# A change to a kernel

A Trainium2 kernel in Tile for eight cores. Each change is traced through the code before it is run; then its result is given, and at the end why.

## The inputs

From the reference program:

~~~python
D_MODEL = 1024
BATCH = 1
SEQ = 256
DEPTH = 1
HEAD_DIM = 64
MOBA_HEADS = 8
SB_HEADS = 8
MOBA_WIDTH = MOBA_HEADS * HEAD_DIM
SB_WIDTH = SB_HEADS * HEAD_DIM
MOBA_BLOCK = 256
MOBA_TOPK = 3
MOBA_Q_CHUNK = 16
SB_Q_BLOCK = 128
MEM_TOKENS = 256
X_HEADS = 4
X_HEAD_DIM = 128
X_WIDTH = X_HEADS * X_HEAD_DIM
D_FF = 4 * D_MODEL
IN_COLS = 3 * MOBA_WIDTH + 3 * SB_WIDTH + 2 * D_MODEL
RMS_EPS = 1e-6
NEG = -1e30
kernel_name = "hybrid_moba_stickbreak_gated_block"
_drawn_inputs = setup_float32
def setup_float32(seed: int = 0) -> dict:
    key = jax.random.key(0)
    ks = jax.random.split(key, 20)
    def w(k, shape, fan_in):
        return jax.random.normal(k, shape, jnp.float32) * (fan_in ** -0.5)
    def gain(k, shape):
        return 1.0 + 0.02 * jax.random.normal(k, shape, jnp.float32)
    L = DEPTH
    return {
        "x": jax.random.normal(ks[0], (BATCH, SEQ, D_MODEL), jnp.float32),
        "mem": jax.random.normal(ks[1], (BATCH, MEM_TOKENS, D_MODEL), jnp.float32),
        "g_mix": gain(ks[2], (L, D_MODEL)),
        "w_in": w(ks[3], (L, D_MODEL, IN_COLS), D_MODEL),
        "w_br_moba": w(ks[4], (L, MOBA_WIDTH, D_MODEL), MOBA_WIDTH),
        "w_br_sb": w(ks[5], (L, SB_WIDTH, D_MODEL), SB_WIDTH),
        "w_out": w(ks[6], (L, D_MODEL, D_MODEL), D_MODEL),
        "g_cross": gain(ks[7], (L, D_MODEL)),
        "g_mem": gain(ks[8], (L, D_MODEL)),
        "w_xq": w(ks[9], (L, D_MODEL, X_WIDTH), D_MODEL),
        "w_xkv": w(ks[10], (L, D_MODEL, 2 * X_WIDTH), D_MODEL),
        "w_xo": w(ks[11], (L, X_WIDTH, D_MODEL), X_WIDTH),
        "g_mlp": gain(ks[12], (L, D_MODEL)),
        "w_up": w(ks[13], (L, D_MODEL, D_FF), D_MODEL),
        "w_down": w(ks[14], (L, D_FF, D_MODEL), D_FF),
        "g_final": gain(ks[15], (D_MODEL,)),
    }
def setup_float32(seed=0):
    import zlib
    import numpy as np
    out = dict(_drawn_inputs(seed))
    spreads = {}
    factors = {'g_mix': 5.273, 'g_cross': 8.0, 'g_mem': 8.0, 'g_mlp': 9.989, 'g_final': 8.056}
    for name, (base, spread) in spreads.items():
        noise = np.random.default_rng([zlib.crc32(name.encode()), seed]).standard_normal(out[name].shape)
        drawn = base * np.exp(spread * noise) if base else spread * noise
        out[name] = __import__('jax').numpy.asarray(drawn.astype(out[name].dtype))
    for name, factor in factors.items():
        out[name] = (out[name] * factor).astype(out[name].dtype)
    return out
def setup_inputs():
    return {k: jnp.asarray(v).astype(jnp.bfloat16) for k, v in setup_float32(0).items()}
~~~

## The kernel

This version passes the check below.

~~~python
from concourse import mybir, bass
from concourse import masks
from concourse.libnrt import PhysicalAddress, get_dma_mask_from_physical, logical_to_physical_core_id
BF = mybir.dt.bfloat16
F16 = mybir.dt.float16
F32 = mybir.dt.float32
ACT = mybir.ActivationFunctionType
OP = mybir.AluOpType
AX = mybir.AxisListType
ALL8 = ("core_a", "core_b", "hbm")
GROUPS = [list(range(8))]
EPS = 1e-6
def input_shard_spec():
    return {
        "w_br_moba": (None, None, ALL8),
        "w_br_sb": (None, None, ALL8),
        "w_out": (None, ALL8, None),
        "w_xkv": (None, None, ALL8),
        "w_up": (None, None, ALL8),
        "w_down": (None, ALL8, None),
    }
def kernel(tc, ins, outs):
    nc = tc.nc
    out = outs[0]
    x_d, mem_d, w_in = ins["x"][0], ins["mem"][0], ins["w_in"][0]
    w_qkv = w_in[:, 0:3072].rearrange("(p k) (t j h c) -> p k t j h c", k=8, t=2, j=3, h=8)
    w_gate = w_in[:, 3072:5120].rearrange("(p k) (t s c) -> p k t s c", k=8, t=2, s=8)
    with tc.manual_schedule(), tc.sbuf_pool(name="sb", bufs=1) as sb, tc.psum_pool(name="ps", bufs=7) as psp, tc.psum_pool(name="pw", bufs=1) as pwp:
        def T(name, shape, dt):
            return sb.tile(shape, dt, name=name)
        def PS(name, shape, dt=F32):
            return psp.tile(shape, dt, name=name, tag="ps")
        e0 = T("e0", [128, 8, 256], F16)
        e1 = [T("e1a", [128, 8, 128], F16), T("e1b", [128, 8, 128], F16)]
        e2 = [T("e2a", [128, 8, 128], F16), T("e2b", [128, 8, 128], F16)]
        e4 = [T("e4a", [128, 8, 128], BF), T("e4b", [128, 8, 128], BF)]
        e5 = [T("e5a", [128, 8, 128], BF), T("e5b", [128, 8, 64], BF), T("e5c", [128, 8, 64], BF)]
        e6 = e0[:].bitcast(BF)
        shared = [t[:] for t in [e0] + e1 + e2 + e4 + e5]
        with tc.collective(replica_groups=GROUPS, shared_outs=shared, sems=14) as cc:
            sem = cc.sems
            def gather(i, dst, src):
                n = cc.remote_dma_broadcast_einops(dst[:], src, remote_sem=sem[i], repeat="R p f -> S p R f")
                cc.wait_inc(sem[i], n, acquire=[dst[:]])
            def alltoall(i, dst, src):
                n = cc.remote_dma_broadcast_einops(dst[:], src, remote_sem=sem[i], rearrange="R p S f -> S p R f")
                cc.wait_inc(sem[i], n, acquire=[dst[:]])
            def after(dma, inst):
                tc.add_manual_dep(dma.ins, inst.ins.name, mybir.DependencyInfo(mybir.DependencyClass.Sync, mybir.DependencyReason.DATA))
            x_t = T("x_t", [128, 2, 1024], BF)
            xv = x_d.rearrange("(t p) d -> p t d", p=128)
            pid_s = nc.sync.partition_id()
            nc.scalar.dma_start(out=x_t[:, 0], in_=xv[:, 0])
            nc.scalar.dma_start(out=x_t[:, 1], in_=xv[:, 1])
            gmix = T("gmix", [128, 8], BF)
            nc.scalar.dma_start(out=gmix[:], in_=ins["g_mix"][0].rearrange("(p k) -> p k", k=8))
            nc.scalar.preload_act_table_set("natural_log_exp_and_others")
            wqk = [None, None]
            for t in (1, 0):
                wqk[t] = T("wqk%d" % t, [128, 8, 2, 64], BF)
                for j in range(2):
                    nc.sync.dma_start(out=wqk[t][:, :, j], in_=w_qkv[:, :, t, j, bass.ds(pid_s, 1), :].rearrange("p k a c -> p k (a c)"))
            wv = T("wv", [128, 8, 2, 64], BF)
            for t in (1, 0):
                nc.sync.dma_start(out=wv[:, :, t], in_=w_qkv[:, :, t, 2, bass.ds(pid_s, 1), :].rearrange("p k a c -> p k (a c)"))
            wg = T("wg", [128, 8, 2, 128], BF)
            for t in range(2):
                nc.sync.dma_start(out=wg[:, :, t], in_=w_gate[:, :, t, bass.ds(pid_s, 1), :].rearrange("p k a c -> p k (a c)"))
            mem_t = T("mem_t", [128, 2, 1024], BF)
            nc.sync.dma_start(out=mem_t[:, 0], in_=mem_d[0:128, :])
            wbr = T("wbr", [128, 8, 128], BF)
            nc.sync.dma_start(out=wbr[0:64], in_=ins["w_br_moba"][0].rearrange("(s d) c -> d s c", d=64))
            nc.sync.dma_start(out=wbr[64:128], in_=ins["w_br_sb"][0].rearrange("(s d) c -> d s c", d=64))
            nc.sync.dma_start(out=mem_t[:, 1], in_=mem_d[128:256, :])
            gmem = T("gmem", [128, 8], BF)
            nc.sync.dma_start(out=gmem[:], in_=ins["g_mem"][0].rearrange("(p k) -> p k", k=8))
            glr = T("glr", [16, 128], BF)
            nc.sync.dma_start(out=glr[0:8], in_=ins["g_cross"][0].rearrange("(k p) -> k p", p=128))
            nc.sync.dma_start(out=glr[8:16], in_=ins["g_mlp"][0].rearrange("(k p) -> k p", p=128))
            nones = T("nones", [128, 128], BF)
            nc.vector.memset(nones[:], -1.0)
            wz = T("wz", [128, 512], BF)
            nc.vector.memset(wz[:], 0.0)
            idb = T("idb", [128, 128], BF)
            masks.make_identity(nc, idb[:])
            id2 = T("id2", [128, 2, 256], BF)
            nc.vector.memset(id2[:], 0.0)
            ones_f = T("ones_f", [128, 128], F32)
            nc.vector.memset(ones_f[:], 1.0)
            ones_m = T("ones_m", [128, 128], BF)
            nc.vector.memset(ones_m[:], 1.0 / 1024)
            ones_h = T("ones_h", [128, 128], F16)
            nc.vector.memset(ones_h[:], 1.0)
            ss3 = T("ss3", [128, 2], F32)
            nc.vector.memset(ss3[:], 0.0)
            epst = T("epst", [128, 1], F32)
            nc.vector.memset(epst[:], EPS)
            ngm = T("ngm", [128, 128], BF)
            nc.vector.memset(ngm[:], 0.0)
            slopes = T("slopes", [128, 8], F32)
            for h in range(8):
                nc.vector.memset(slopes[:, h:h + 1], 2.0 ** (-(h + 1)))
            nsuf = T("nsuf", [128, 128], BF)
            nc.gpsimd.affine_select(out=nsuf[:], in_=nones[:], pattern=[[-1, 128]], compare_op=OP.is_ge, fill=0.0, base=0, channel_multiplier=1)
            nc.gpsimd.affine_select(out=ngm[:], in_=ngm[:], pattern=[[1, 128]], compare_op=OP.is_gt, fill=-1e30, base=0, channel_multiplier=-1)
            ali = T("ali", [128, 384], F32)
            nc.gpsimd.iota(ali[:, 0:128], pattern=[[1, 128]], base=0, channel_multiplier=-1, allow_small_or_imprecise_dtypes=True)
            nc.gpsimd.iota(ali[:, 128:384], pattern=[[1, 256]], base=-128, channel_multiplier=-1, allow_small_or_imprecise_dtypes=True)
            nc.gpsimd.affine_select(out=ali[:, 0:128], in_=ali[:, 0:128], pattern=[[-1, 128]], compare_op=OP.is_ge, fill=-1e32, base=0, channel_multiplier=1)
            nc.gpsimd.affine_select(out=ali[:, 128:384], in_=ali[:, 128:384], pattern=[[-1, 256]], compare_op=OP.is_ge, fill=-1e32, base=128, channel_multiplier=1)
            pid_p = nc.gpsimd.partition_id()
            gmem_f = T("gmem_f", [128, 8], F32)
            slope = T("slope", [128, 1], F32)
            nc.gpsimd.tensor_copy(slope[:], slopes[:, bass.ds(pid_p, 1)])
            ali_b = T("ali_b", [128, 384], BF)
            nc.gpsimd.tensor_scalar(ali_b[:], ali[:], slope[:], None, op0=OP.mult)
            sel = T("sel", [128, 2, 32], BF)
            nc.gpsimd.tensor_copy(id2[:, 0, 0:128], idb[:])
            nc.gpsimd.tensor_copy(id2[:, 1, 128:256], idb[:])
            nc.gpsimd.tensor_copy(sel[:], id2[:, :, bass.ds(pid_p * 32, 32)])
            warm = pwp.tile([128, 512], F32, name="warm", tag="pw")
            def keep_warm(n):
                for _ in range(n):
                    nc.tensor.matmul(warm[:], nones[:], wz[:], start=True, stop=True)
            keep_warm(5)
            idf = T("idf", [128, 128], F32)
            nc.vector.tensor_copy(idf[:], idb[:])
            idh = T("idh", [128, 128], F16)
            nc.vector.tensor_copy(idh[:], idb[:])
            gmix_f = T("gmix_f", [128, 8], F32)
            junk = T("junk", [128, 1024], F32)
            xss = T("xss", [128, 2], F32)
            rstd = T("rstd", [128, 2], F32)
            junk2 = T("junk2", [128, 1024], BF)
            nc.vector.scalar_tensor_tensor(junk2[:], x_t[:, 0], 1.0 / 1024, x_t[:, 0], OP.mult, OP.mult, accum_out=xss[:, 0:1])
            nc.vector.tensor_copy(gmix_f[:], gmix[:])
            nc.scalar.activation(junk[:], x_t[:, 1], ACT.Square, scale=1.0 / 32, accum_out=xss[:, 1:2])
            xg = T("xg", [128, 8, 256], F16)
            pts = [PS("pt", [128, 2, 256], BF) for _ in range(4)]
            for t in range(2):
                for k in range(8):
                    nc.tensor.transpose(pts[k // 2][:, k % 2, t * 128:t * 128 + 128], x_t[:, t, k::8], idb[:])
            diag = T("diag", [128, 2, 128], F32)
            def evac_x(k):
                if k >= 6:
                    nc.scalar.activation(xg[:, k], pts[k // 2][:, k % 2], ACT.Copy, scale=gmix_f[:, k:k + 1])
                else:
                    nc.vector.tensor_scalar(xg[:, k], pts[k // 2][:, k % 2], gmix_f[:, k:k + 1], None, op0=OP.mult)
            nc.scalar.activation(rstd[:], xss[:], ACT.Ln, bias=epst[:])
            nc.scalar.activation(rstd[:], rstd[:], ACT.Exp, scale=-0.5)
            for k in (0, 1, 2, 3, 6, 7):
                evac_x(k)
            for t in range(2):
                nc.vector.tensor_scalar(diag[:, t], idf[:], rstd[:, t:t + 1], None, op0=OP.mult)
            for k in (4, 5):
                evac_x(k)
            keep_warm(1)
            zps = PS("zps", [128, 384])
            nc.tensor.matmul(zps[:, 0:128], idb[:], ngm[:], start=True, stop=True)
            nc.tensor.matmul(zps[:, 256:384], idb[:], ngm[:], start=False, stop=True, skip_group_check=True)
            rps = PS("rps", [128, 256])
            qkp = {}
            def qk_mm(t, ks, first):
                for k in ks:
                    nc.tensor.matmul(qkp[t][:], wqk[t][:, k].rearrange("p j c -> p (j c)"), xg[:, k], start=(first and k == ks[0]), stop=(k == 5))
            qkp[1] = PS("qkp", [128, 256])
            qk_mm(1, (0, 1, 2), True)
            for t in range(2):
                nc.tensor.matmul(rps[:, t * 128:t * 128 + 128], ones_f[:], diag[:, t], start=True, stop=True)
            qk_mm(1, (3, 6, 7, 4, 5), False)
            rbc = T("rbc", [128, 256], F32)
            nc.scalar.copy(rbc[:], rps[:])
            qTs = [T("qTa", [128, 256], F32), T("qTb", [128, 256], F16)]
            kTs = [T("kTa", [128, 256], F32), T("kTb", [128, 256], F16)]
            for t in (1, 0):
                if t == 0:
                    qkp[t] = PS("qkp", [128, 256])
                    qk_mm(0, (0, 1, 2, 3, 6, 7, 4, 5), True)
                r0 = 64 * t
                nc.vector.scalar_tensor_tensor(qTs[t][r0:r0 + 64], qkp[t][0:64], 0.125, rbc[0:64], OP.mult, OP.mult)
                nc.vector.tensor_tensor(kTs[t][r0:r0 + 64], qkp[t][64:128], rbc[64:128], op=OP.mult)
            sps = [PS("sps", [128, 128]), PS("sps", [128, 256])]
            nc.tensor.matmul(sps[1][:], idb[:], ali_b[:, 128:384], start=True, stop=True)
            nc.tensor.matmul(sps[0][:], idb[:], ali_b[:, 0:128], start=True, stop=True)
            nc.tensor.matmul(zps[:, 0:256], kTs[1][64:128, 0:128], qTs[1][64:128, :], start=False, stop=True, skip_group_check=True)
            nc.tensor.matmul(zps[:, 256:384], kTs[1][64:128, 128:256], qTs[1][64:128, 128:256], start=False, stop=True, skip_group_check=True)
            vps = [PS("vps", [128, 128]) for _ in range(2)]
            def v_mm(t):
                for k in range(8):
                    nc.tensor.matmul(vps[t][:], xg[:, k, t * 128:t * 128 + 128], wv[:, k].rearrange("p t c -> p (t c)"), start=(k == 0), stop=(k == 7))
            v_mm(0)
            nc.tensor.matmul(sps[1][:], qTs[0][0:64, 128:256], kTs[0][0:64, :], start=False, stop=True, skip_group_check=True)
            nc.tensor.matmul(sps[0][:], qTs[0][0:64, 0:128], kTs[0][0:64, 0:128], start=False, stop=True, skip_group_check=True)
            az = T("az", [128, 384], F32)
            l_t = T("l_t", [128, 384], F16)
            r_hi = T("r_hi", [128, 384], BF)
            r_lo = T("r_lo", [128, 384], BF)
            nmx = T("nmx", [128, 2], F32)
            prc = T("prc", [128, 2], F32)
            psum_ = T("psum_", [128, 2], F32)
            p_t = T("p_t", [128, 384], F16)
            a_t = T("a_t", [128, 384], F16)
            v_t = T("v_t", [128, 2, 128], F16)
            tsl = (slice(0, 128), slice(128, 384))
            def suffix(lh, lo, rh):
                nc.tensor.matmul(zps[:, 0:384], lh[:], rh[:], start=False, stop=True, skip_group_check=True)
                nc.tensor.matmul(zps[:, 128:256], lo[:], rh[:, 256:384], start=False, stop=True, skip_group_check=True)
            def gate_mm(t, ks):
                for k in ks:
                    nc.tensor.matmul(gps[t][:], wg[:, k, t], xg[:, k], start=(k == 0), stop=(k == 7))
            r_f = T("r_f", [128, 384], F32)
            nc.scalar.activation(az[:], zps[:], ACT.Abs)
            nc.vector.tensor_scalar(r_f[:], zps[:], 0.0, None, op0=OP.max)
            nc.scalar.activation(az[:], az[:], ACT.Exp, scale=-1.0)
            nc.scalar.activation(l_t[:], az[:], ACT.Ln, bias=1.0)
            nc.vector.tensor_copy(r_hi[:], r_f[:])
            for t in (1, 0):
                nc.vector.tensor_reduce(nmx[:, t:t + 1], sps[t][:], axis=AX.X, op=OP.max, negate=True)
            nc.vector.tensor_tensor(r_lo[:], r_f[:], r_hi[:], op=OP.subtract)
            gps = [PS("gps", [128, 256]), PS("gps", [128, 256])]
            v_mm(1)
            suffix(nsuf, nones, r_hi)
            suffix(nsuf, nones, l_t)
            suffix(nsuf, nones, r_lo)
            nc.scalar.activation(v_t[:, 0], vps[0][:], ACT.Copy, scale=rstd[:, 0:1])
            for t in (1, 0):
                nc.scalar.activation(p_t[:, tsl[t]], sps[t][:], ACT.Exp, bias=nmx[:, t:t + 1], accum_out=psum_[:, t:t + 1])
                nc.vector.reciprocal(prc[:, t:t + 1], psum_[:, t:t + 1])
                nc.vector.tensor_scalar(p_t[:, tsl[t]], p_t[:, tsl[t]], prc[:, t:t + 1], None, op0=OP.mult)
            nc.scalar.activation(v_t[:, 1], vps[1][:], ACT.Copy, scale=rstd[:, 1:2])
            nc.scalar.activation(a_t[:], zps[:], ACT.Exp)
            nc.scalar.preload_act_table_set("sigmoid_and_others")
            ptp = [PS("ptp", [128, 128], F16), PS("ptp", [128, 256], F16)]
            pT = T("pT", [128, 384], F16)
            for i in range(2):
                nc.tensor.transpose(ptp[1][:, 128 * i:128 * i + 128], p_t[:, 128 + 128 * i:256 + 128 * i], idh[:])
            nc.vector.tensor_copy(pT[:, 128:384], ptp[1][:])
            gate_mm(0, range(0, 4))
            nc.tensor.transpose(ptp[0][:], p_t[:, 0:128], idh[:])
            nc.vector.tensor_copy(pT[:, 0:128], ptp[0][:])
            gate_mm(0, range(4, 6))
            gt = T("gt", [128, 2, 256], F32)
            def gate_act(t):
                nc.vector.tensor_tensor(gt[:, t], gps[t][:], rbc[:], op=OP.mult)
                nc.scalar.activation(gt[:, t], gt[:, t], ACT.Sigmoid)
            ops = [PS("ops", [128, 128]) for _ in range(2)]
            o_t = [T("o_ta", [128, 128], F16), T("o_tb", [128, 128], F16)]
            for h in range(2):
                for r0, src in ((64, a_t), (0, pT)):
                    nc.tensor.matmul(ops[h][r0:r0 + 64, :], v_t[:, 0, r0:r0 + 64], src[:, 128 * h:128 * h + 128], start=True, stop=(h == 0), tile_position=(0, r0))
                    if h == 1:
                        nc.tensor.matmul(ops[h][r0:r0 + 64, :], v_t[:, 1, r0:r0 + 64], src[:, 256:384], start=False, stop=True, tile_position=(0, r0))
                i_o = nc.vector.tensor_copy(o_t[h][:], ops[h][:])
                gather(1 + h, e1[h], o_t[h][:])
            nc.gpsimd.tensor_copy(gmem_f[:], gmem[:])
            wo = T("wo", [128, 1024], BF)
            after(nc.sync.dma_start(out=wo[:], in_=ins["w_out"][0]), i_o)
            wxkv = T("wxkv", [128, 8, 128], BF)
            nc.sync.dma_start(out=wxkv[:], in_=ins["w_xkv"][0].rearrange("(p k) c -> p k c", k=8))
            wxq = T("wxq", [128, 8, 512], BF)
            wxq_d = ins["w_xq"][0].rearrange("(k p) c -> p k c", p=128)
            for i in range(3):
                nc.sync.dma_start(out=wxq[:, 2 * i:2 * i + 2], in_=wxq_d[:, 2 * i:2 * i + 2])
            mss = T("mss", [128, 2], F32)
            mrs = T("mrs", [128, 2], F32)
            mg = T("mg", [128, 8, 256], F16)
            mps = [None] * 4
            gate_mm(0, range(6, 8))
            nc.scalar.activation(junk[:], mem_t[:, 0], ACT.Square, accum_out=mss[:, 0:1])
            gate_act(0)
            gate_mm(1, range(8))
            def mem_tr(t):
                for i in (2 * t, 2 * t + 1):
                    mps[i] = PS("mps", [128, 2, 256], BF)
                    for k in range(2):
                        for u in range(2):
                            nc.tensor.transpose(mps[i][:, k, u * 128:u * 128 + 128], mem_t[:, u, 2 * i + k::8], idb[:])
            def evac_mem(k, eng):
                if eng is nc.vector:
                    nc.vector.tensor_scalar(mg[:, k], mps[k // 2][:, k % 2], gmem_f[:, k:k + 1], None, op0=OP.mult)
                else:
                    nc.scalar.activation(mg[:, k], mps[k // 2][:, k % 2], ACT.Copy, scale=gmem_f[:, k:k + 1])
            mem_tr(0)
            gate_act(1)
            nc.scalar.activation(junk[:], mem_t[:, 1], ACT.Square, accum_out=mss[:, 1:2])
            nc.scalar.preload_act_table_set("natural_log_exp_and_others")
            nc.scalar.activation(mrs[:], mss[:], ACT.Ln, scale=1.0 / 1024, bias=epst[:])
            nc.scalar.activation(mrs[:], mrs[:], ACT.Exp, scale=-0.5)
            for k in (0, 1):
                evac_mem(k, nc.vector)
            m0 = T("m0", [128, 256], F16)
            m1 = T("m1", [128, 256], F16)
            m_t = T("m_t", [128, 256], F16)
            for h in range(2):
                yps = [PS("yps", [128, 128]) for t in range(2)]
                for s in range(8):
                    for t in range(2):
                        nc.tensor.matmul(yps[t][:], wbr[64 * t:64 * t + 64, s], e1[h][64 * t:64 * t + 64, s], start=(s == 0), stop=(s == 7), tile_position=(64 * t, 0))
                ts = slice(128 * h, 128 * h + 128)
                nc.vector.tensor_tensor(m0[:, ts], yps[0][:], gt[:, 0, ts], op=OP.mult)
                nc.vector.tensor_tensor(m1[:, ts], yps[1][:], gt[:, 1, ts], op=OP.mult)
                nc.vector.tensor_tensor(m_t[:, ts], m0[:, ts], m1[:, ts], op=OP.add)
            mem_tr(1)
            for k in (2, 3):
                evac_mem(k, nc.vector)
            glp = PS("glp", [128, 16], BF)
            nc.tensor.transpose(glp[:], glr[:], idb[0:16, 0:16])
            gl = T("gl", [128, 16], BF)
            nc.vector.tensor_copy(gl[:], glp[:])
            xp = [T("xpa", [128, 8, 4, 32], F16), T("xpb", [128, 8, 4, 32], F16)]
            for h in range(2):
                for c in range(2):
                    wp_ = PS("wp_", [128, 2, 256])
                    for i in range(2):
                        cb = 4 * h + 2 * c + i
                        nc.tensor.matmul(wp_[:, i], wo[:, 128 * cb:128 * cb + 128], m_t[:], start=True, stop=True)
                    dst = xp[h][:, :, 2 * c:2 * c + 2, :].rearrange("p s c t -> p c s t")
                    src = wp_[:].rearrange("p c (s t) -> p c s t", s=8)
                    if c == 0:
                        nc.vector.tensor_copy(dst, src)
                    else:
                        i_xp = nc.scalar.copy(dst, src)
                alltoall(3 + h, e2[h], xp[h][:].rearrange("p s c t -> p s (c t)"))
                if h == 0:
                    for u in range(2):
                        nc.vector.tensor_scalar(diag[:, u], idf[:], mrs[:, u:u + 1], None, op0=OP.mult)
            for k in (4, 5):
                evac_mem(k, nc.vector)
            kvps = PS("kvps", [128, 256])
            def kv_mm(ks):
                for k in ks:
                    nc.tensor.matmul(kvps[:], wxkv[:, k], mg[:, k], start=(k == 0), stop=(k == 7))
            kv_mm(range(0, 4))
            mrp = PS("mrp", [128, 256])
            for t in range(2):
                nc.tensor.matmul(mrp[:, t * 128:t * 128 + 128], ones_f[:], diag[:, t], start=True, stop=True)
            mrbc = T("mrbc", [128, 256], F32)
            for k in (6, 7):
                evac_mem(k, nc.scalar)
            nc.scalar.copy(mrbc[:], mrp[:])
            for i in range(3, 4):
                d = nc.sync.dma_start(out=wxq[:, 2 * i:2 * i + 2], in_=wxq_d[:, 2 * i:2 * i + 2])
                if i == 3:
                    after(d, i_xp)
            xt = [PS("xta", [128, 4, 32]), PS("xtb", [128, 4, 32])]
            x1g = T("x1g", [128, 8, 32], F16)
            sq = T("sq", [128, 8, 32], BF)
            for h in range(2):
                for c in range(4):
                    cb = 4 * h + c
                    for u in range(2):
                        nc.tensor.matmul(xt[h][:, c], x_t[:, u, 128 * cb:128 * cb + 128], sel[:, u], start=(c == 0 and u == 0), stop=True, skip_group_check=True)
            kv_mm(range(4, 8))
            kv_t = T("kv_t", [128, 256], F16)
            def x1_half(h):
                for r in range(8):
                    nc.tensor.matmul(xt[h][:].rearrange("p c t -> p (c t)"), idh[:], e2[h][:, r], start=False, stop=True, skip_group_check=True)
                hs = slice(4 * h, 4 * h + 4)
                if h == 1:
                    nc.scalar.activation(sq[:, hs], xt[h][:], ACT.Square)
                nc.vector.tensor_tensor(x1g[:, hs], xt[h][:], gl[:, hs].unsqueeze(2).to_broadcast([128, 4, 32]), op=OP.mult)
                if h == 0:
                    nc.scalar.activation(sq[:, hs], xt[h][:], ACT.Square)
            i_kv = nc.vector.tensor_tensor(kv_t[:], kvps[:], mrbc[:], op=OP.mult)
            gather(0, e0, kv_t[:])
            x1_half(0)
            x1_half(1)
            gsum = T("gsum", [128, 128], F32)
            nc.gpsimd.tensor_copy(gsum[:, 0:32], idf[:, 0:32])
            for g in range(1, 4):
                nc.gpsimd.tensor_tensor(gsum[:, 0:32], gsum[:, 0:32], idf[:, 32 * g:32 * g + 32], op=OP.add)
            nc.gpsimd.tensor_scalar(gsum[:, 0:32], gsum[:, 0:32], 1.0 / 1024, None, op0=OP.mult)
            for g in range(1, 4):
                nc.gpsimd.tensor_copy(gsum[:, 32 * g:32 * g + 32], gsum[:, 0:32])
            wxo = T("wxo", [128, 4, 1024], BF)
            wxo_d = ins["w_xo"][0].rearrange("(k p) c -> p k c", p=128)
            for i in range(4):
                d = nc.sync.dma_start(out=wxo[:, :, 256 * i:256 * i + 256], in_=wxo_d[:, :, 256 * i:256 * i + 256])
                if i == 0:
                    after(d, i_kv)
            wup = T("wup", [128, 8, 512], BF)
            wup_d = ins["w_up"][0].rearrange("(k p) c -> p k c", p=128)
            for i in range(2):
                nc.sync.dma_start(out=wup[:, 2 * i:2 * i + 2], in_=wup_d[:, 2 * i:2 * i + 2])
            q2p = PS("q2p", [128, 4, 32])
            def q2_mm(ks):
                for k in ks:
                    for h in range(4):
                        nc.tensor.matmul(q2p[:, h], wxq[:, k, 128 * h:128 * h + 128], x1g[:, k], start=(k == 0 and h == 0), stop=(k == 7), skip_group_check=True)
            q2_mm(range(0, 4))
            ssp = PS("ssp", [128, 32])
            for k in range(8):
                nc.tensor.matmul(ssp[:], ones_m[:], sq[:, k], start=(k == 0), stop=(k == 7))
            q2_mm(range(4, 8))
            r1 = T("r1", [128, 32], F32)
            q2T = T("q2T", [128, 4, 32], F16)
            nc.scalar.activation(r1[:], ssp[:], ACT.Ln, bias=epst[:])
            nc.scalar.activation(r1[:], r1[:], ACT.Exp, scale=-0.5)
            nc.vector.scalar_tensor_tensor(q2T[:], q2p[:], 128 ** -0.5, r1[:].unsqueeze(1).to_broadcast([128, 4, 32]), OP.mult, OP.mult)
            s2p = PS("s2p", [128, 256])
            for h in range(4):
                nc.tensor.matmul(s2p[32 * h:32 * h + 32, :], q2T[:, h], e0[:, h], start=True, stop=True, tile_position=(0, 32 * h))
            vx = T("vx", [128, 4, 2, 128], F16)
            vtp = [PS("vtp", [128, 2, 2, 128], F16) for _ in range(2)]
            for h in range(4):
                for m in range(2):
                    nc.tensor.transpose(vtp[h // 2][:, h % 2, m], e0[:, 4 + h, 128 * m:128 * m + 128], idh[:])
            nm2 = T("nm2", [128, 1], F32)
            nc.vector.tensor_reduce(nm2[:], s2p[:], axis=AX.X, op=OP.max, negate=True)
            nc.vector.tensor_copy(vx[:, 0:2], vtp[0][:])
            p2 = T("p2", [128, 256], F16)
            l2 = T("l2", [128, 1], F32)
            nc.scalar.activation(p2[:], s2p[:], ACT.Exp, bias=nm2[:], accum_out=l2[:])
            nc.scalar.copy(vx[:, 2:4], vtp[1][:])
            nc.vector.reciprocal(l2[:], l2[:])
            p2tp = PS("p2tp", [128, 2, 128], F16)
            for m in range(2):
                nc.tensor.transpose(p2tp[:, m], p2[:, 128 * m:128 * m + 128], idh[:])
            dl = T("dl", [128, 128], F16)
            nc.vector.tensor_scalar(dl[:], idh[:], l2[:], None, op0=OP.mult)
            lbp = PS("lbp", [128, 128])
            nc.tensor.matmul(lbp[:], ones_h[:], dl[:], start=True, stop=True)
            p2T = T("p2T", [128, 2, 128], F16)
            nc.vector.tensor_copy(p2T[:], p2tp[:])
            o2p = PS("o2p", [128, 4, 32])
            for h in range(4):
                for m in range(2):
                    nc.tensor.matmul(o2p[:, h], vx[:, h, m], p2T[:, m, 32 * h:32 * h + 32], start=(m == 0), stop=(m == 1))
            lb = T("lb", [128, 4, 32], F32)
            nc.scalar.copy(lb[:], lbp[:].rearrange("p (h t) -> p h t", h=4))
            o2T = T("o2T", [128, 4, 32], F16)
            nc.vector.tensor_tensor(o2T[:], o2p[:], lb[:], op=OP.mult)
            keep_warm(2)
            h3 = [T("h3a", [128, 4, 32], BF), T("h3b", [128, 4, 32], BF)]
            x2h = T("x2h", [128, 8, 32], F16)
            for j in range(2):
                for c in range(4):
                    cb = 4 * j + c
                    for h in range(4):
                        nc.tensor.matmul(xt[j][:, c], wxo[:, h, 128 * cb:128 * cb + 128], o2T[:, h], start=False, stop=True, skip_group_check=True)
                js = slice(4 * j, 4 * j + 4)
                gs = slice(8 + 4 * j, 12 + 4 * j)
                i_h3 = nc.vector.tensor_tensor(h3[j][:], xt[j][:], gl[:, gs].unsqueeze(2).to_broadcast([128, 4, 32]), op=OP.mult)
                i_x2 = nc.scalar.copy(x2h[:, js], xt[j][:])
                gather(5 + j, e4[j], h3[j][:].rearrange("p c t -> p (c t)"))
            for i in range(2, 4):
                d = nc.sync.dma_start(out=wup[:, 2 * i:2 * i + 2], in_=wup_d[:, 2 * i:2 * i + 2])
                if i == 2:
                    after(d, i_h3)
            wdn = T("wdn", [128, 4, 1024], BF)
            wdn_d = ins["w_down"][0].rearrange("(k p) c -> p k c", p=128)
            for i in range(4):
                fs, cs = slice(2 * (i % 2), 2 * (i % 2) + 2), slice(512 * (i // 2), 512 * (i // 2) + 512)
                nc.sync.dma_start(out=wdn[:, fs, cs], in_=wdn_d[:, fs, cs])
            gfin = T("gfin", [128, 256], BF)
            for g in range(4):
                nc.sync.dma_start(out=gfin[32 * g:32 * g + 32], in_=ins["g_final"][256 * g:256 * g + 256].partition_broadcast(32))
            keep_warm(2)
            x2r = PS("x2r", [128, 2, 128])
            for j in range(2):
                for g in range(4):
                    nc.tensor.matmul(x2r[32 * g:32 * g + 32, j], x2h[:, 2 * g + j], idh[:], start=True, stop=True, skip_group_check=True, tile_position=(0, 32 * g))
            ss2 = T("ss2", [128, 1], F32)
            nc.scalar.activation(junk[:, 0:256], x2r[:].rearrange("p j c -> p (j c)"), ACT.Square, accum_out=ss2[:])
            x2f = T("x2f", [128, 256], F32)
            nc.scalar.copy(x2f[:], x2r[:].rearrange("p j c -> p (j c)"))
            ups = [PS("ups", [128, 256]) for _ in range(4)]
            u2 = T("u2", [128, 4, 256], BF)
            u_r = T("u_r", [128, 4, 256], BF)
            for j in range(2):
                e4v = e4[j][:].rearrange("p r (c t) -> p c r t", c=4)
                for f, c in [(f, c) for cs in ((0, 1), (2, 3)) for f in range(4) for c in cs] if j else [(f, c) for f in range(4) for c in range(4)]:
                        nc.tensor.matmul(ups[f][:], wup[:, 4 * j + c, 128 * f:128 * f + 128], e4v[:, c], start=(j == 0 and c == 0), stop=(j == 1 and c == 3))
                if j == 0:
                    g2p = PS("g2p", [128, 1])
                    nc.tensor.matmul(g2p[:], gsum[:], ss2[:], start=True, stop=True)
                    r2 = T("r2", [128, 1], F32)
                    nc.vector.tensor_scalar(r2[:], g2p[:], EPS, None, op0=OP.add)
                    nc.vector.reciprocal(r2[:], r2[:])
            for f in range(4):
                nc.scalar.activation(u_r[:, f], ups[f][:], ACT.Relu)
                nc.vector.tensor_tensor(u2[:, f], u_r[:, f], u_r[:, f], op=OP.mult)
            pieces = [[(0, 0), (1, 0), (0, 1), (1, 1)], [(2, 0), (3, 0)], [(2, 1), (3, 1)]]
            p5 = [T("p5a", [128, 8, 128], BF), T("p5b", [128, 8, 64], BF), T("p5c", [128, 8, 64], BF)]
            for n, blocks in enumerate(pieces):
                dps = {gj: PS("dps", [128, 256]) for gj in blocks}
                for fs in (((0,), (1,), (2,), (3,)) if n == 0 else ((0, 1), (2, 3)) if n == 1 else ((0, 1, 2, 3),)):
                    for g, j in blocks:
                        cb = 2 * g + j
                        for f in fs:
                            nc.tensor.matmul(dps[g, j][:], wdn[:, f, 128 * cb:128 * cb + 128], u2[:, f], start=(f == 0), stop=(f == 3))
                for i, gj in enumerate(blocks):
                    dst = p5[n][:, :, 32 * i:32 * i + 32]
                    src = dps[gj][:].rearrange("p (s t) -> p s t", s=8)
                    if i % 2 == (n > 0):
                        nc.scalar.copy(dst, src)
                    else:
                        nc.vector.tensor_copy(dst, src)
                alltoall(7 + n, e5[n], p5[n][:])
            x3 = T("x3", [128, 256], F32)
            x3g = T("x3g", [128, 256], F32)
            g3p = PS("g3p", [128, 1])
            for n, blocks in enumerate(pieces):
                x3p = PS("x3p", [128, 256])
                for r in range(8):
                    for i, (g, j) in enumerate(blocks):
                        nc.tensor.matmul(x3p[32 * g:32 * g + 32, 128 * j:128 * j + 128], e5[n][:, r, 32 * i:32 * i + 32], idb[:], start=(r == 0 and j == blocks[0][1]), stop=(r == 7), tile_position=(0, 32 * g), skip_group_check=True)
                jc = slice(128 * blocks[0][1], 128 * blocks[-1][1] + 128)
                pr = slice(32 * blocks[0][0], 32 * blocks[-1][0] + 32)
                nc.vector.scalar_tensor_tensor(x3[pr, jc], x3p[pr, jc], r2[pr], x2f[pr, jc], OP.mult, OP.add)
                nc.scalar.activation(junk[pr, jc], x3[pr, jc], ACT.Square, accum_out=ss3[pr, n // 2:n // 2 + 1])
                nc.vector.tensor_tensor(x3g[pr, jc], x3[pr, jc], gfin[pr, jc], op=OP.mult)
            for j in range(2):
                nc.tensor.matmul(g3p[:], gsum[:], ss3[:, j:j + 1], start=(j == 0), stop=(j == 1))
            r3 = T("r3", [128, 1], F32)
            nc.scalar.activation(r3[:], g3p[:], ACT.Ln, bias=epst[:])
            nc.scalar.activation(r3[:], r3[:], ACT.Exp, scale=-0.5)
            fin = T("fin", [128, 256], BF)
            nc.vector.tensor_scalar(fin[:, 0:128], x3g[:, 0:128], r3[:], None, op0=OP.mult)
            nc.scalar.activation(fin[:, 128:256], x3g[:, 128:256], ACT.Copy, scale=r3[:])
            for arm in tc.SwitchCoreId([mybir.EngineType.Pool]):
                rank = arm.logical % 8
                masks_ = []
                for r in range(8):
                    src = logical_to_physical_core_id(arm.logical - rank + r, arm.node_id_4)
                    dst = logical_to_physical_core_id(arm.logical - rank, arm.node_id_4)
                    masks_.append(get_dma_mask_from_physical(src, dst))
                to = PhysicalAddress.from_phys(dst, node_id=arm.node_id_4)
                n_in = sum(bin(m).count("1") for m in masks_)
                for h in range(4):
                    hp = slice(32 * h, 32 * h + 32)
                    cc.remote_dma(e6[hp, rank], fin[hp], remote_sem=sem[10 + h], pid=to.pnc, routing_id=to.rid, dma_engine_mask=masks_[rank])
                if rank == 0:
                    for h in range(4):
                        cc.wait_inc(sem[10 + h], n_in, acquire=[e0[32 * h:32 * h + 32]])
            ov = out[0].rearrange("(r t) (g j) -> g t r j", t=32, g=4)
            for g in range(4):
                nc.sync.dma_start(out=ov[g], in_=e6[32 * g:32 * g + 32])
~~~

## The check

Each version is built for the chip and then run in the instruction-level simulator with its race detector on. The run must end, and the outputs must be finite and agree with the reference within bounds. A version can fail by a data race, a semaphore race, a deadlock, NaN or inf, wrong values, a read of memory that it has not written, or a refusal by the build. The simulator fills memory that was never written with NaN and refuses most reads of bytes that still belong to an earlier tile. Tile gives a tile its slot at its first write; tiles of one tag take their slots in the order in which the code first writes them, while other ready work may be reordered; a deadlock over slots is found when the kernel is built. The race detector takes semaphore waits and drains, with what follows from them, as order. Queue order serves between TensorE's matmuls and transposes, except in the row-tile case below; on another engine it does not order a compute instruction's write after an earlier compute instruction's read, whatever the distance. It also counts as data races, when nothing orders them, two engines on one PSUM bank and 32-partition quadrant, reads included; two matmuls from different row tiles of one tiling mode into one bank and quadrant; and two Pool instructions in which different Q7 cores both read or both write the same 16 partitions, the cores being counted from each operand's start partition. A wait on an engine's compute instruction covers its earlier compute instructions. Most reads of SBUF or PSUM bytes last written under another tensor's name are refused, padding included.

## Change 1, to the kernel above

~~~diff
--- before.py
+++ after.py
@@ -34,8 +34,8 @@
         e1 = [T("e1a", [128, 8, 128], F16), T("e1b", [128, 8, 128], F16)]
         e2 = [T("e2a", [128, 8, 128], F16), T("e2b", [128, 8, 128], F16)]
         e4 = [T("e4a", [128, 8, 128], BF), T("e4b", [128, 8, 128], BF)]
-        e5 = [T("e5a", [128, 8, 128], BF), T("e5b", [128, 8, 64], BF), T("e5c", [128, 8, 64], BF)]
-        e6 = e0[:].bitcast(BF)
+        e5 = [T("e5a", [128, 8, 128], BF), T("e5b", [128, 8, 96], BF), T("e5c", [128, 8, 32], BF)]
+        e6 = [e0[32 * g:32 * g + 32].bitcast(BF) for g in range(4)]
         shared = [t[:] for t in [e0] + e1 + e2 + e4 + e5]
         with tc.collective(replica_groups=GROUPS, shared_outs=shared, sems=14) as cc:
             sem = cc.sems
@@ -91,7 +91,7 @@
             nc.vector.memset(ones_m[:], 1.0 / 1024)
             ones_h = T("ones_h", [128, 128], F16)
             nc.vector.memset(ones_h[:], 1.0)
-            ss3 = T("ss3", [128, 2], F32)
+            ss3 = T("ss3", [32, 3], F32)
             nc.vector.memset(ss3[:], 0.0)
             epst = T("epst", [128, 1], F32)
             nc.vector.memset(epst[:], EPS)
@@ -365,13 +365,6 @@
             gather(0, e0, kv_t[:])
             x1_half(0)
             x1_half(1)
-            gsum = T("gsum", [128, 128], F32)
-            nc.gpsimd.tensor_copy(gsum[:, 0:32], idf[:, 0:32])
-            for g in range(1, 4):
-                nc.gpsimd.tensor_tensor(gsum[:, 0:32], gsum[:, 0:32], idf[:, 32 * g:32 * g + 32], op=OP.add)
-            nc.gpsimd.tensor_scalar(gsum[:, 0:32], gsum[:, 0:32], 1.0 / 1024, None, op0=OP.mult)
-            for g in range(1, 4):
-                nc.gpsimd.tensor_copy(gsum[:, 32 * g:32 * g + 32], gsum[:, 0:32])
             wxo = T("wxo", [128, 4, 1024], BF)
             wxo_d = ins["w_xo"][0].rearrange("(k p) c -> p k c", p=128)
             for i in range(4):
@@ -452,18 +445,18 @@
             for i in range(4):
                 fs, cs = slice(2 * (i % 2), 2 * (i % 2) + 2), slice(512 * (i // 2), 512 * (i // 2) + 512)
                 nc.sync.dma_start(out=wdn[:, fs, cs], in_=wdn_d[:, fs, cs])
-            gfin = T("gfin", [128, 256], BF)
-            for g in range(4):
-                nc.sync.dma_start(out=gfin[32 * g:32 * g + 32], in_=ins["g_final"][256 * g:256 * g + 256].partition_broadcast(32))
+            gfin = T("gfin", [32, 1024], BF)
+            nc.sync.dma_start(out=gfin[:], in_=ins["g_final"][0:1024].partition_broadcast(32))
             keep_warm(2)
-            x2r = PS("x2r", [128, 2, 128])
+            x2f = T("x2f", [32, 2, 512], F32)
+            ss2 = T("ss2", [32, 2], F32)
             for j in range(2):
-                for g in range(4):
-                    nc.tensor.matmul(x2r[32 * g:32 * g + 32, j], x2h[:, 2 * g + j], idh[:], start=True, stop=True, skip_group_check=True, tile_position=(0, 32 * g))
-            ss2 = T("ss2", [128, 1], F32)
-            nc.scalar.activation(junk[:, 0:256], x2r[:].rearrange("p j c -> p (j c)"), ACT.Square, accum_out=ss2[:])
-            x2f = T("x2f", [128, 256], F32)
-            nc.scalar.copy(x2f[:], x2r[:].rearrange("p j c -> p (j c)"))
+                x2r = PS("x2r", [32, 4, 128])
+                for c in range(4):
+                    nc.tensor.matmul(x2r[:, c], x2h[:, 4 * j + c], idh[:], start=(c == 0), stop=True, skip_group_check=True)
+                x2v = x2r[:].rearrange("p c t -> p (c t)")
+                nc.scalar.activation(junk[0:32, 0:512], x2v, ACT.Square, scale=1.0 / 32, accum_out=ss2[:, j:j + 1])
+                nc.scalar.copy(x2f[:, j], x2v)
             ups = [PS("ups", [128, 256]) for _ in range(4)]
             u2 = T("u2", [128, 4, 256], BF)
             u_r = T("u_r", [128, 4, 256], BF)
@@ -472,52 +465,60 @@
                 for f, c in [(f, c) for cs in ((0, 1), (2, 3)) for f in range(4) for c in cs] if j else [(f, c) for f in range(4) for c in range(4)]:
                         nc.tensor.matmul(ups[f][:], wup[:, 4 * j + c, 128 * f:128 * f + 128], e4v[:, c], start=(j == 0 and c == 0), stop=(j == 1 and c == 3))
                 if j == 0:
-                    g2p = PS("g2p", [128, 1])
-                    nc.tensor.matmul(g2p[:], gsum[:], ss2[:], start=True, stop=True)
-                    r2 = T("r2", [128, 1], F32)
-                    nc.vector.tensor_scalar(r2[:], g2p[:], EPS, None, op0=OP.add)
+                    r2 = T("r2", [32, 1], F32)
+                    nc.vector.tensor_scalar(r2[:], ss2[:, 0:1], ss2[:, 1:2], EPS, op0=OP.add, op1=OP.add)
                     nc.vector.reciprocal(r2[:], r2[:])
             for f in range(4):
                 nc.scalar.activation(u_r[:, f], ups[f][:], ACT.Relu)
                 nc.vector.tensor_tensor(u2[:, f], u_r[:, f], u_r[:, f], op=OP.mult)
-            pieces = [[(0, 0), (1, 0), (0, 1), (1, 1)], [(2, 0), (3, 0)], [(2, 1), (3, 1)]]
-            p5 = [T("p5a", [128, 8, 128], BF), T("p5b", [128, 8, 64], BF), T("p5c", [128, 8, 64], BF)]
-            for n, blocks in enumerate(pieces):
-                dps = {gj: PS("dps", [128, 256]) for gj in blocks}
-                for fs in (((0,), (1,), (2,), (3,)) if n == 0 else ((0, 1), (2, 3)) if n == 1 else ((0, 1, 2, 3),)):
-                    for g, j in blocks:
-                        cb = 2 * g + j
+            pieces = [(0, 1, 2, 3), (4, 5, 6), (7,)]
+            forder = [((0,), (1,), (2,), (3,)), ((0, 1), (2, 3)), ((0, 1, 2, 3),)]
+            p5 = [T("p5" + "abc"[n], [128, 8, 32 * len(cbs)], BF) for n, cbs in enumerate(pieces)]
+            for n, cbs in enumerate(pieces):
+                dps = {cb: PS("dps", [128, 256]) for cb in cbs}
+                for fs in forder[n]:
+                    for cb in cbs:
                         for f in fs:
-                            nc.tensor.matmul(dps[g, j][:], wdn[:, f, 128 * cb:128 * cb + 128], u2[:, f], start=(f == 0), stop=(f == 3))
-                for i, gj in enumerate(blocks):
+                            nc.tensor.matmul(dps[cb][:], wdn[:, f, 128 * cb:128 * cb + 128], u2[:, f], start=(f == 0), stop=(f == 3))
+                for i, cb in enumerate(cbs):
                     dst = p5[n][:, :, 32 * i:32 * i + 32]
-                    src = dps[gj][:].rearrange("p (s t) -> p s t", s=8)
-                    if i % 2 == (n > 0):
+                    src = dps[cb][:].rearrange("p (s t) -> p s t", s=8)
+                    if cb % 2:
+                        nc.vector.tensor_copy(dst, src)
+                    else:
                         nc.scalar.copy(dst, src)
-                    else:
-                        nc.vector.tensor_copy(dst, src)
                 alltoall(7 + n, e5[n], p5[n][:])
-            x3 = T("x3", [128, 256], F32)
-            x3g = T("x3g", [128, 256], F32)
-            g3p = PS("g3p", [128, 1])
-            for n, blocks in enumerate(pieces):
-                x3p = PS("x3p", [128, 256])
+            x3 = T("x3", [32, 1024], F32)
+            x3g = T("x3g", [32, 1024], F32)
+            x2v = x2f[:].rearrange("p j c -> p (j c)")
+            ms3 = T("ms3", [32, 1], F32)
+            r3 = T("r3", [32, 1], F32)
+            for n, cbs in enumerate(pieces):
+                w = 128 * len(cbs)
+                cs = slice(128 * cbs[0], 128 * cbs[0] + w)
+                x3p = PS("x3p", [32, w])
                 for r in range(8):
-                    for i, (g, j) in enumerate(blocks):
-                        nc.tensor.matmul(x3p[32 * g:32 * g + 32, 128 * j:128 * j + 128], e5[n][:, r, 32 * i:32 * i + 32], idb[:], start=(r == 0 and j == blocks[0][1]), stop=(r == 7), tile_position=(0, 32 * g), skip_group_check=True)
-                jc = slice(128 * blocks[0][1], 128 * blocks[-1][1] + 128)
-                pr = slice(32 * blocks[0][0], 32 * blocks[-1][0] + 32)
-                nc.vector.scalar_tensor_tensor(x3[pr, jc], x3p[pr, jc], r2[pr], x2f[pr, jc], OP.mult, OP.add)
-                nc.scalar.activation(junk[pr, jc], x3[pr, jc], ACT.Square, accum_out=ss3[pr, n // 2:n // 2 + 1])
-                nc.vector.tensor_tensor(x3g[pr, jc], x3[pr, jc], gfin[pr, jc], op=OP.mult)
-            for j in range(2):
-                nc.tensor.matmul(g3p[:], gsum[:], ss3[:, j:j + 1], start=(j == 0), stop=(j == 1))
-            r3 = T("r3", [128, 1], F32)
-            nc.scalar.activation(r3[:], g3p[:], ACT.Ln, bias=epst[:])
+                    for i in range(len(cbs)):
+                        nc.tensor.matmul(x3p[:, 128 * i:128 * i + 128], e5[n][:, r, 32 * i:32 * i + 32], idb[:], start=(r == 0 and i == 0), stop=(r == 7), skip_group_check=True)
+                nc.vector.scalar_tensor_tensor(x3[:, cs], x3p[:], r2[:], x2v[:, cs], OP.mult, OP.add)
+                if n < 2:
+                    nc.scalar.activation(junk[0:32, cs], x3[:, cs], ACT.Square, scale=1.0 / 32, accum_out=ss3[:, n:n + 1])
+                else:
+                    nc.vector.scalar_tensor_tensor(junk[0:32, cs], x3[:, cs], 1.0 / 1024, x3[:, cs], OP.mult, OP.mult, accum_out=ss3[:, n:n + 1])
+                    nc.vector.tensor_scalar(ms3[:], ss3[:, 0:1], ss3[:, 1:2], EPS, op0=OP.add, op1=OP.add)
+                if n < 2:
+                    nc.gpsimd.tensor_tensor(x3g[:, cs], x3[:, cs], gfin[:, cs], op=OP.mult)
+                else:
+                    nc.vector.tensor_tensor(x3g[:, cs], x3[:, cs], gfin[:, cs], op=OP.mult)
+            nc.scalar.activation(r3[:], ss3[:, 2:3], ACT.Ln, bias=ms3[:])
             nc.scalar.activation(r3[:], r3[:], ACT.Exp, scale=-0.5)
-            fin = T("fin", [128, 256], BF)
-            nc.vector.tensor_scalar(fin[:, 0:128], x3g[:, 0:128], r3[:], None, op0=OP.mult)
-            nc.scalar.activation(fin[:, 128:256], x3g[:, 128:256], ACT.Copy, scale=r3[:])
+            fin = T("fin", [32, 1024], BF)
+            for g in range(4):
+                cs = slice(256 * g, 256 * g + 256)
+                if g % 2:
+                    nc.scalar.activation(fin[:, cs], x3g[:, cs], ACT.Copy, scale=r3[:])
+                else:
+                    nc.vector.tensor_scalar(fin[:, cs], x3g[:, cs], r3[:], None, op0=OP.mult)
             for arm in tc.SwitchCoreId([mybir.EngineType.Pool]):
                 rank = arm.logical % 8
                 masks_ = []
@@ -527,12 +528,12 @@
                     masks_.append(get_dma_mask_from_physical(src, dst))
                 to = PhysicalAddress.from_phys(dst, node_id=arm.node_id_4)
                 n_in = sum(bin(m).count("1") for m in masks_)
-                for h in range(4):
-                    hp = slice(32 * h, 32 * h + 32)
-                    cc.remote_dma(e6[hp, rank], fin[hp], remote_sem=sem[10 + h], pid=to.pnc, routing_id=to.rid, dma_engine_mask=masks_[rank])
+                for g in range(4):
+                    cs = slice(256 * g, 256 * g + 256)
+                    cc.remote_dma(e6[g][:, rank], fin[:, cs], remote_sem=sem[10 + g], pid=to.pnc, routing_id=to.rid, dma_engine_mask=masks_[rank])
                 if rank == 0:
-                    for h in range(4):
-                        cc.wait_inc(sem[10 + h], n_in, acquire=[e0[32 * h:32 * h + 32]])
+                    for g in range(4):
+                        cc.wait_inc(sem[10 + g], n_in, acquire=[e0[32 * g:32 * g + 32]])
             ov = out[0].rearrange("(r t) (g j) -> g t r j", t=32, g=4)
             for g in range(4):
-                nc.sync.dma_start(out=ov[g], in_=e6[32 * g:32 * g + 32])
+                nc.sync.dma_start(out=ov[g], in_=e6[g])
~~~

### Trace

1. The diff in order, without judgement.
 - `e5` widths go from 128/64/64 to 128/96/32; `e6` becomes four partition slices of `e0`, each bitcast to BF.
 - `ss3` is [32, 3]; the Pool block that built `gsum` is removed.
 - `gfin` is [32, 1024], loaded by one DMA.
 - `x2r` becomes two tag-`ps` tiles [32, 4, 128]; `x2f` is [32, 2, 512]; `ss2` is [32, 2].
 - `r2` comes from a DVE `tensor_scalar`; `g2p` goes.
 - `pieces` are four, three and one column blocks, with `dps` keyed by `cb`.
 - `x3`, `x3g`, `fin` are [32, 1024]; `ms3` is new, `g3p` goes, and Pool computes two `x3g` parts.
 - The last remote DMAs take column slices of `fin` on `sem[10..13]`, and the output DMAs read `e6[g]`.

2. Do the `e5` shapes match their senders? `p5[n]` is `[128, 8, 32 * len(cbs)]`, so f is 128, 96, 32, and `e5` holds 128, 96, 32. The total is 2048+1536+512 = 4096 bytes, as before. Semaphores 7, 8, 9 are each used once. Every `p5` column is written: i = 0..3 covers 0:128, i = 0..2 covers 0:96, i = 0 covers 0:32. The shapes agree.

3. Does any reader of a removed name remain? Outside the removed Pool block that built it, `gsum` was read only by the `g2p` and `g3p` matmuls, and both are removed. The Pool operations removed read `idf` and wrote only `gsum`; the `wxo` gate depends on `i_kv`, not on them. Nothing is orphaned.

4. `x2r`: for j = 0, c = 0 has `start=True` and writes columns 0:128 of quadrant 0. The Trainium skill's PSUM page says such a matmul clears the written-bits of the whole 2 KiB bank in the quadrants written, and that a later matmul without the flag overwrites where the bit is clear. So c = 1, 2, 3 overwrite once each. The tile is 4*128*4 = 2048 bytes, one bank. `x2h[:, 4 * j + c]` is [128, 32] F16 and `idh` is F16, giving [32, 128] in natural column order. Both readers are on ScalarE, and each j has its own tile. All 512 columns and 32 partitions read were written.

5. `ss2[:, j]` is the sum of (x/32)^2, which is sum/1024. `r2` adds both halves and EPS, then takes the reciprocal; the former matrix had the same 1/1024. The squared ReLU is scaled by rstd squared, so the reciprocal without a root keeps its meaning. Operands are F32 in SBUF at partition 0, with one [32, 1] pointer scalar and one immediate. Legal.

6. Can the seven `ps` slots lock? After `xt` is released by `i_h3` and `i_x2`, the first writes run `x2r`, `x2r`, four `ups`, then four `dps`. Four `ups` and four `dps` would be eight, but a `dps` waiting for a slot waits on the `x2r` readers or on `Relu` of an `ups`, all earlier in the code and needing no `dps`. Piece 1 takes three `dps`, freed by piece 0's evacuations; piece 2 takes one. The three `x3p` need `dps` evacuations, also earlier. Remote waits for `e5` depend on sends issued by every core before its own `x3p` work. No cycle appears.

7. `dps` values: for n = 0, `fs` runs one f at a time over four blocks, and each block gets f = 0 with `start` and f = 3 with `stop`. For n = 1 cb = 4 gets f 0, 1 and then 2, 3. For n = 2 cb = 7 gets f 0..3. Each block has its own bank, so one start cannot clear another's bits. Evacuation puts odd cb on DVE and even on ScalarE, both able to read PSUM.

8. `x3p`: w = 512, 384, 128, at most one bank. At r = 0, i = 0 clears quadrant 0 of the bank; i = 1..3 overwrite; r = 1..7 add. `e5[n][:, r, 32 * i:32 * i + 32]` as stationary yields 32 tokens by 128 columns. Column slices are 0:512, 512:896, 896:1024, and `x2v` is then the flattened `x2f`, matching. The old PSUM-view `x2v` is not read after the rebinding. K is the full 128, so no row tiles differ.

9. Does a second engine writing `junk` race? ScalarE writes 0:512 and 512:896; DVE writes 896:1024, last written by ScalarE's memory Square over the full width. Tile tracks writes after writes on tiles and emits the semaphore. The same tracking orders `ms3` after the two ScalarE accumulations into `ss3[:, 0:1]` and `ss3[:, 1:2]`. The value is ss0+ss1+EPS, and the `Ln` input `ss3[:, 2:3]` with bias `ms3` completes the mean exactly once.

10. The new Pool `tensor_tensor` reads `x3` F32 and `gfin` BF and writes `x3g` F32. All three are SBUF, starting at partition 0, so Pool's lack of PSUM access is not met. The two calls use the same cores for the same partitions and disjoint columns, so no different-core pair forms. `gfin` is wholly loaded by its DMA. The engine converts elementwise inputs through fp32. DVE fills columns 896:1024, so `fin` group 3 (768:1024) reads from both writers, and Tile waits on both. No DVE instruction has SBUF inputs in different quadrants, so that hang condition is absent.

11. Final transfer: `e6[g][:, rank]` is [32, 256] at partitions 32g, and the source `fin[:, cs]` is [32, 256] at partitions 0:32. A DMA may cross partitions; the shape and engine mask per transfer equal the old ones, so `n_in` holds. Could a sender overwrite core 0's `e0` while core 0 reads it? Every `fin` part depends on `r3`, hence on all `e5` pieces, including core 0's. Core 0 sends those after `p5`, which follows `o2T`, which consumed both the `s2p` and `vx` reads of `e0`. That orders the overwrite.

12. Output: `ov[g]` is t, r, j = 32, 8, 256 and `e6[g]` is [32, 8, 256]. Column 256g+j equals `fin` column order, and each quadrant is acquired on its own semaphore. SBUF growth is about 12 KiB on a sum near 140 KiB, far under the 208 KiB usable.

13. No fault remains standing. The riskiest new access is the remote write into `e0` from a `fin` assembled by three engines; `r3`'s dependence on `ss3[:, 2:3]` and `ms3` closes the remote side, and Tile's tracking of `x3g` closes the local side. The forecast is a pass, with small doubt left for builder checks on the sliced bitcast and the mixed-dtype Pool multiply.

Verdict before the run: it passes the check (chance of passing: 85 in 100).

### Result

The version passed the check.

## Why change 1 passed

A near version read memory that it had not written, or went out of bounds:

~~~text
concourse.bass_interp.WorkerFailure: Worker process crashed during simulation: 2 (exit code 1), 4 (exit code 1), 5 (exit code 1), 6 (exit code 1), 8 (exit code 1)
Worker 2 raised RuntimeError: Attempt to read data for sbuf tensor e6a_115 (id: 16) accessed memory that's uninitialized
(The other workers' errors are in this exception's `raised`, and on stderr.)
~~~

From that version to this one:

~~~diff
--- before.py
+++ after.py
@@ -36,6 +36,6 @@
         e4 = [T("e4a", [128, 8, 128], BF), T("e4b", [128, 8, 128], BF)]
         e5 = [T("e5a", [128, 8, 128], BF), T("e5b", [128, 8, 96], BF), T("e5c", [128, 8, 32], BF)]
-        e6 = [T("e6" + "abcd"[g], [32, 8, 256], BF) for g in range(4)]
-        shared = [t[:] for t in [e0] + e1 + e2 + e4 + e5 + e6]
+        e6 = [e0[32 * g:32 * g + 32].bitcast(BF) for g in range(4)]
+        shared = [t[:] for t in [e0] + e1 + e2 + e4 + e5]
         with tc.collective(replica_groups=GROUPS, shared_outs=shared, sems=14) as cc:
             sem = cc.sems
@@ -534,6 +534,6 @@
                 if rank == 0:
                     for g in range(4):
-                        cc.wait_inc(sem[10 + g], n_in, acquire=[e6[g][:]])
+                        cc.wait_inc(sem[10 + g], n_in, acquire=[e0[32 * g:32 * g + 32]])
             ov = out[0].rearrange("(r t) (g j) -> g t r j", t=32, g=4)
             for g in range(4):
-                nc.sync.dma_start(out=ov[g], in_=e6[g][:])
+                nc.sync.dma_start(out=ov[g], in_=e6[g])
~~~

The easiest place to break is the last read. `nc.sync.dma_start(out=ov[g], in_=e6[g])` stands after the switch, so all eight cores run it. Every core's `cc.remote_dma(e6[g][:, rank], ...)` targets one core, the one of rank 0 (`dst` is `arm.logical - rank`). Only that core receives finished rows; the other seven never have theirs filled by this transfer.

In the near version `e6` was four separate tiles, `[32, 8, 256]` each, listed in `shared`. On the other seven cores nothing writes them, and the output DMA reads unwritten memory. No wait saves that read: `cc.wait_inc` only announces a count, here in the rank 0 arm, and the join pads the other arms up to it without moving any rows. The message says so: `e6a_115`, "accessed memory that's uninitialized". Rank 0 is likely not among the crashed workers, though the message does not map workers to ranks.

The line that holds is `e6 = [e0[32 * g:32 * g + 32].bitcast(BF) for g in range(4)]`. `gather(0, e0, kv_t[:])` is a broadcast that fills all of `e0` on every core, so each read finds bytes written under the same name. Those seven cores copy old key and value data to their own output; likely only rank 0's output is compared, since the version passes.

The deciding rule, from the check's text and the message, is that in the simulator a DMA may not read SBUF memory that was never written. The kernel before the change had the same protection in `e6 = e0[:].bitcast(BF)`.

On a chip. No chip run of this version is shown, and a pass in the simulator leaves that open.

The trace in hindsight. No step asked who writes `e6` on cores of rank other than 0, so the pass was forecast without closing the place where the near version failed. Steps 11 and 12 followed only core 0: "each quadrant is acquired on its own semaphore" describes the rank 0 arm, while the read runs on all cores.

Step 13 is false in "a `fin` assembled by three engines": `fin` is written by two, DVE for groups 0 and 2 and ScalarE for 1 and 3; Pool writes only `x3g`. Its "riskiest new access" is also not the one the near version broke on.

Step 6 miscounts in "Piece 1 takes three `dps`, freed by piece 0's evacuations": once `x2r` and the `ups` are read, seven slots hold piece 0's four `dps` and piece 1's three, so only piece 2's `dps` needs an evacuation of piece 0. Its conclusion, no cycle, stands.

The byte counts hold on recounting: `e5` 2048+1536+512 = 4096 bytes, growth about 11.5 KiB. The result settles the doubts about the sliced bitcast and the mixed-dtype Pool multiply.

To carry over. When a gather target on one core is moved or re-declared, check that a read of it after the switch finds bytes written on every core that executes that read, under that tensor's name.
